# A change to a kernel

A Trainium2 kernel in raw Bass. Each change is traced through the code before it is run; then its result is given, and at the end why.

## The inputs

From the reference program:

~~~python
D_MODEL = 1024
BATCH = 1
SEQ = 256
DEPTH = 2
HEAD_DIM = 64
MIX_WIDTH = D_MODEL
N_HEADS_A = (MIX_WIDTH // 2) // (2 * HEAD_DIM)
DV_A = 2 * HEAD_DIM
N_HEADS_B = (MIX_WIDTH // 2) // HEAD_DIM
DILATED_PATTERNS = ((128, 1), (512, 4), (2048, 16))
N_HEADS_C = (MIX_WIDTH // 2) // HEAD_DIM
MOBA_BLOCK = 256
MOBA_TOPK = 3
MOBA_Q_CHUNK = 16
N_HEADS_D = (MIX_WIDTH // 2) // HEAD_DIM
FORGET_BIAS_INIT = 4.0
Q_BLOCK = 128
NUM_BUCKETS = 32
MAX_DISTANCE = 128
N_BIAS_HEADS = max(N_HEADS_A + N_HEADS_B, N_HEADS_C)
D_FF = -(-8 * D_MODEL // (3 * 256)) * 256
LN_EPS = 1e-5
DEEPNORM_ALPHA = (2 * DEPTH) ** 0.25
DEEPNORM_BETA = (8 * DEPTH) ** -0.25
ATTN_SCALE = HEAD_DIM ** -0.5
AB_SIZES = [N_HEADS_A * 2 * HEAD_DIM, N_HEADS_A * 2 * HEAD_DIM, N_HEADS_A * DV_A,
            N_HEADS_B * HEAD_DIM, N_HEADS_B * HEAD_DIM, N_HEADS_B * HEAD_DIM]
CD_SIZES = [N_HEADS_C * HEAD_DIM] * 3 + [N_HEADS_D * HEAD_DIM] * 3 + [N_HEADS_D]
IN_AB = sum(AB_SIZES)
NA_KH = 8
def setup_inputs(seed=0):
    out = dict(first_inputs(seed))
    for name, value in second_inputs(seed + 1).items():
        if name != "x":
            out[name + "_2"] = value
    return out
def setup_inputs(seed=0):
    import zlib
    import numpy as np
    out = dict(_drawn_inputs(seed))
    spreads = {}
    factors = {'b_ada': 3.955,
     'diff_subln_g': 8.0,
     'forget_b': 32.056,
     'b_ada_2': 2.797,
     'norm_g_2': 8.0,
     'qk_norm_g_2': 8.0,
     'na_rpb_2': 8.0,
     'wa_sink_2': 8.0}
    for name, (base, spread) in spreads.items():
        noise = np.random.default_rng([zlib.crc32(name.encode()), seed]).standard_normal(out[name].shape)
        drawn = base * np.exp(spread * noise) if base else spread * noise
        out[name] = jnp.asarray(drawn.astype(out[name].dtype))
    for name, factor in factors.items():
        out[name] = (out[name] * factor).astype(out[name].dtype)
    return out
~~~

## The kernel

This version passes the check below. Parts that the changes do not touch are left out, as marked.

~~~python
from contextlib import ExitStack
import numpy as np
import concourse.bass as bass
from concourse import mybir
F32 = mybir.dt.float32
F32R = mybir.dt.float32r
ALU = mybir.AluOpType
ACT = mybir.ActivationFunctionType
AX = mybir.AxisListType
P = 128
D = 1024
NT = D // P
T = 256
# ... lines 14 to 16 left out
HD = 64
# ... lines 18 to 24 left out
SCALE = HD ** -0.5
LAMBDA_INIT = 0.8 - 0.6
NA_H = 8
RPB_H, RPB_W = 15, 31
NEG = -1e30
BIAS_L = 384
# ... lines 31 to 34 left out
NA_ROWS, NA_WIDTH = 7, 128
NA_LINE = 2 * NA_H * NA_ROWS * NA_WIDTH
T5_COPIES = 16
def shape_constants():
# ... lines 39 to 42 left out
    half = np.arange(P) // HD
# ... lines 44 to 87 left out
    def __init__(self, sem, credit=0):
        self.sem, self.total, self.credit = sem, credit, credit
    def take(self, n):
        at = self.total
# ... lines 92 to 104 left out
def each(eng, lo, hi, unroll, body, chain=None, links=0):
    for s in range(lo, hi):
        body(At(None, s, 1, 1))
class Chain:
    def __init__(self, eng, sem):
        self.eng, self.sem, self.k, self.reg, self.per = eng, sem, 0, None, 0
# ... lines 111 to 119 left out
    def wait(self, k):
        self.eng.wait_ge(self.sem, self.reg * self.per + k if self.reg is not None else k)
    def link(self, ins):
        self.wait(self.mark(ins))
class Chunk:
    def __init__(self, n, kind, weight, k0, kt, c0, cw, order):
        self.n, self.kind, self.weight = n, kind, weight
# ... lines 127 to 131 left out
class Stage:
    def __init__(self, kind, *, ada=None, bias=None, bias_in=None, chunks=None, diff=None,
                 first=None, gain=None, gain_b=None, gate=None, groups=None, h_wait=None, half=None, hidden=None,
                 hi=None, host=None, items=None, koff=None, ktile=None, last_ln=None, layer=None, hosted=None,
                 mm=None, n=None, name=None, nblk=None, need=None, normed=None, o_wait=None, out=None, pairs=None,
                 q_in=None, qoff=None, qtile=None, ready=None, rmm=None, ro=None, root=None, rows=None, sums=None, scale=None,
                 shift=None, silu=None, sink=None, sq=None, steps=None, take=None, unroll=None, vblk=None,
                 vcol=None, vrow=None, vw=None, what=None, x=None, x_out=None, a32=None, halves=None, sub=None):
        self.kind, self.ada, self.bias, self.bias_in = kind, ada, bias, bias_in
        self.chunks, self.diff, self.first, self.gain, self.gain_b = chunks, diff, first, gain, gain_b
        self.gate, self.groups, self.h_wait, self.half, self.hidden = gate, groups, h_wait, half, hidden
        self.hi, self.host, self.items, self.koff, self.ktile = hi, host, items, koff, ktile
        self.last_ln, self.layer, self.hosted, self.mm, self.n = last_ln, layer, hosted, mm, n
        self.name, self.nblk, self.need, self.normed, self.o_wait, self.out = name, nblk, need, normed, o_wait, out
        self.pairs, self.q_in, self.qoff, self.qtile, self.ready = pairs, q_in, qoff, qtile, ready
        self.rmm, self.ro, self.root, self.rows, self.sums, self.scale = rmm, ro, root, rows, sums, scale
# ... lines 148 to 159 left out
        self.chunks, self.host, self.grp = chunks, host, grp
# ... lines 161 to 174 left out
def _build(nc, ctx, a, c, out):
    def sem(name):
        return ctx.enter_context(nc.semaphore(name))
    def sb(name, shape, dt=F32):
        return ctx.enter_context(nc.sbuf_tensor(name, shape, dt))
    X = sb("X", [P, NT, 2 * T])
# ... lines 181 to 188 left out
    ident = sb("ident", [P, P])
    ones = sb("ones", [P, P])
    head_sum = sb("head_sum", [P, 32])
    rotate = sb("rotate", [P, P])
    SILU_C = sb("silu_c", [P, 24])
    C_COLS = sb("c_cols", [P, 24])
# ... lines 195 to 197 left out
    E_COLS = sb("head_gain_cols", [P, 9])
# ... lines 199 to 202 left out
    SINK = sb("sink", [P, 16])
# ... lines 204 to 207 left out
    NSINK = sb("neg_sink", [P, 16])
    MX = sb("min_part", [P, 4])
    NM = sb("neg_max", [P, 4])
# ... lines 211 to 216 left out
    def region(name, shape, dt=F32, at=None):
        size = 4 * int(np.prod(shape[1:]))
        if at is None:
            at = used["at"]
            used["at"] = at + (size + 31) // 32 * 32
        return nc.alloc_sbuf_tensor_at(name, shape, dt, offset=at)
    AH = region("hidden_hi", [P, NF, 2 * T], F32R)
    AL = region("hidden_lo", [P, NF, 2 * T], F32R)
    used["at"] = base
    QB = region("q", [P, 8, 2 * T])
    KB = region("k", [P, 8, 2 * T])
    VB = region("v", [P, 4 * 640])
    PR = region("probs", [P, 4, 512])
    PT = region("probs_turned", [P, 4, 4, P])
    BT = region("bias", [P, 4096])
    o_at = used["at"]
    OF = region("o_diff", [P, 4, T])
    COS = region("cos", [P, T], at=o_at)
    SIN = region("sin", [P, T], at=o_at + 4 * T)
    dup = [region(f"dup{k}", [P, P], at=o_at + 8 * T + 4 * P * k) for k in range(2)]
    CAUSAL = region("causal", [P, T])
    NEIGH = region("neighbour", [P, T])
    WINDOW = region("window", [P, 2, T])
# ... lines 240 to 246 stand in the diff
    T5MASK = region("t5_mask", [N_T5, BIAS_L])
    T5ROW = region("t5_rows", [N_T5, BIAS_L])
    RPB = region("rpb_rows", [NA_H, 2, NA_ROWS, NA_WIDTH])
    LROW = region("lambda_rows", [P, 4, HD])
    LPROD = region("lambda_prod", [P, 2, HD])
    FRAW = region("forget_raw", [P, KC, 8])
    assert used["at"] <= nc.sbuf_usable_end
    OUTR = XIN
# ... lines 255 to 264 left out
    BANK = [ctx.enter_context(nc.psum_tensor(f"bank{b}", [P, 512], F32)) for b in range(8)]
    PAIR = [(BANK[0], BANK[1]), (BANK[2], BANK[3])]
    B_T, B_STAT, B_ADA = (BANK[4], BANK[5]), BANK[6], BANK[7]
    B_O = (BANK[6], BANK[7])
    t5_dram = nc.dram_tensor("t5_skew", (T5_COPIES, N_T5, BIAS_L), F32, kind="Internal").ap()
    na_lines = nc.dram_tensor("na_lines", (2 * NA_H, NA_ROWS * NA_WIDTH), F32, kind="Internal").ap()
    na_dram = nc.dram_tensor("na_skew", (64, NA_LINE), F32, kind="Internal").ap()
    landed = [sem(f"chunk_landed{i}") for i in range(RAW)]
    hi_done = sem("hi_done")
    lo_done = (sem("lo_done_even"), sem("lo_done_odd"))
    piece_used = Tally(sem("piece_used"), SPLIT)
    ada_used, ada_sum, ada_out = sem("ada_used"), sem("ada_sum"), sem("ada_out")
# ... lines 277 to 283 stand in the diff
    lam_sum, lam_exp = sem("lambda_sums"), sem("lambda_exp")
    h_ready = Tally(sem("h_ready"), 2)
    mod_src, mod_hi, mod_t2 = Tally(sem("mod_src")), Tally(sem("mod_hi")), Tally(sem("mod_t2"), 2)
    centred = Tally(sem("centred"))
    stat_in, stat_mm = Tally(sem("stat_in")), Tally(sem("stat_mm"), 2)
# ... lines 289 to 307 left out
    credited = [piece_used, ev_act, ev_dve, h_ready, mod_t2, act32, stat_mm, act_ready,
                 exp_done, copied, o_done, qn_read]
    CHUNKS, PIECES, GROUPS, ADA = [], [], [], []
    W = {"ada": [a["w_ada"][0], a["w_ada"][1], a["w_ada_2"][0], a["w_ada_2"][1]]}
# ... lines 312 to 314 left out
    def chunk(kind, w, k0, kt, c0, cw=CW, order=None):
        ch = Chunk(len(CHUNKS), kind, w, k0, kt, c0, cw, order)
# ... lines 317 to 334 left out
        m, at = ch.order
# ... lines 336 to 338 left out
        ch = chunk("a", view(W["ada"][m]), AK * (k % AG), AK, AW * (k // AG), AW, order=(m, k // AG))
# ... lines 340 to 346 left out
    ROUNDS = ((8, 9, 12), (10, 11, 4, 5), (6, 7, 0, 1), (2, 3))
# ... lines 348 to 363 left out
        kind = it.what[0]
# ... lines 365 to 371 left out
    def ada_run(n):
        add("ada", chunks=[ada_chunk() for _ in range(n)], hosted=len(ADA))
    def need(ada, last):
        n = sum(ADA_CHUNKS[:ada]) + D // CW * (last + 1)
        assert n <= len(ADA), (n, len(ADA))
        return n // AG
    def mod(kind, ada, shift, scale, n, gain=None, gain_b=None, last_ln=False):
        s = add(kind, ada=ada, shift=shift, scale=scale, n=n, gain=gain, gain_b=gain_b, last_ln=last_ln,
                need=None if last_ln else need(ada, max(shift, scale)))
        if kind != "mod":
# ... lines 382 to 388 left out
        if not last_ln:
            s.src = mod_src.take(8) if kind != "mod" else None
            s.hi, s.t2, s.h = (t.take(8) for t in (mod_hi, mod_t2, h_ready))
    def ffn(w_in, w_out, n, ada, gate, half, hosted, first):
        steps, host = [], hosted
        for s in range(NF // 2):
            g = chunk("g", view(w_in), 0, KC, CW * s)
            a1 = ada_chunk() if host and len(ADA) < sum(ADA_CHUNKS) else None
            u = chunk("g", view(w_in), 0, KC, DFF + CW * s)
            steps.append(Step(g=g, u=u, host=a1, gg=group("act"), ug=group("dve")))
        done = len(ADA) if steps[-1].host is None and host else None
# ... lines 400 to 402 left out
        for m in range(4):
            cs = [chunk("g", view(w_out), k, min(KC, NF - k), CW * m) for k in range(0, NF, KC)]
            groups.append(Rows(chunks=cs, host=ada_chunk() if steps[-1].host and m < 3 else None,
                               grp=group("dve")))
        add("proj", n=n, groups=groups, ada=ada, gate=gate, half=half, hidden=True, first=first,
            ready=act_ready.total, x_out=x_ready.take(1),
            need=need(ada, gate))
# ... lines 410 to 416 stand in the diff
    def qkv(w, items, n, hosted, q_n, layer):
        st = add("qkv", n=n, items=[], ready=h_ready.total, first=n == T, layer=layer)
        for c0, what in items:
# ... lines 420 to 426 left out
        st.done = ev_act.total
        if layer >= 2:
            st.sq, st.sums, st.root, st.rstd = qn_sq.take(13), qn_sums.take(13), qn_root.take(4), qn_rstd.take(4)
            st.rows = {t: q_n if t < 8 else n for t in range(13)}
# ... lines 431 to 436 left out
        st.hosted = len(ADA)
        state.update(q_in=st.done, normed=None, hosted=st.hosted)
    def heads(qtile, ktile, vcol, out, bias, sink=None, diff=False, nblk=lambda qt: 4, qoff=0, koff=0, vblk=0,
              vrow=640, vw=P):
        return [Half(n=0, p=p, qt=qt, nb=nblk(qt), q=qtile(p), k=ktile(p), qoff=qoff, koff=koff, vblk=vblk,
                     vcol=vcol(p), vw=vw, vrow=vrow, bias=bias and (lambda hh, p=p, qt=qt: bias(p, hh, qt)),
                     sink=None if sink is None else sink(p), diff=diff, out=out(p))
                for p in range(4) for qt in range(2)]
    def attention(halves, sub=None):
        s = add("attn", halves=halves, sub=sub, **state)
        s.bias_in = bias_in.total
        for n, h in enumerate(halves):
# ... lines 449 to 451 left out
            h.sk = sink_done.take(2) if h.sink is not None else None
# ... lines 453 to 456 left out
        for n, h in enumerate(halves):
# ... lines 458 to 460 left out
        at = 0
# ... lines 462 to 464 left out
    def causal_heads(q, k, vcol, out_tile, bias, diff=False):
        return heads(lambda p: q + p, lambda p: k + p, lambda p: vcol + P * p, lambda p: out_tile + p, bias,
                     diff=diff, nblk=lambda qt: qt + 1, vrow=D)
# ... lines 468 to 472 left out
    add("setup")
    ada_run(8)
    mod("mod", 0, 0, 1, T)
# ... lines 476 to 482 stand in the diff
    w_out(a["w_o"][0], T, 0, 2, True, 4)
    mod("ln", 0, 3, 4, T, gain=0, gain_b=32)
    ffn(a["w_ffn_in"][0], a["w_ffn_out"][0], T, 0, 5, False, True, True)
    mod("ln", 1, 0, 1, T, gain=8, gain_b=40)
# ... lines 487 to 493 stand in the diff
    FORGET = PLAN[-1].halves[8:]
    w_out(a["w_o"][1], T, 1, 2, True, 3)
    mod("ln", 1, 3, 4, T, gain=16, gain_b=48)
    ffn(a["w_ffn_in"][1], a["w_ffn_out"][1], T, 1, 5, False, True, True)
    mod("ln", 1, 0, 0, T, gain=24, gain_b=56, last_ln=True)
    for l in range(DEPTH):
        last = l == DEPTH - 1
        n = 2 * T
        mod("rms", 2 + l, 0, 1, n, gain=64 + 24 * l)
        ffn(a["w_ffn_up_2"][l, 0], a["w_ffn_down_2"][l, 0], n, 2 + l, 2, True, True, False)
        mod("rms", 2 + l, 3, 4, n, gain=64 + 24 * l + 8)
# ... lines 505 to 521 left out
        mod("rms", 2 + l, 6, 7, n2, gain=64 + 24 * l + 16)
        ffn(a["w_ffn_up_2"][l, 1], a["w_ffn_down_2"][l, 1], n2, 2 + l, 8, True, True, False)
    add("finish")
    assert len(ADA) == sum(ADA_CHUNKS), len(ADA)
# ... lines 526 to 533 left out
        ch = p.chunk
# ... lines 535 to 547 left out
    def wait_slot(eng, at, f):
        if f(at.u).n < RAW:
            return
        before = lambda s: CHUNKS[f(s).n - RAW]
        if before(at.u).kind == "g":
            wait_split(eng, at, lambda s: before(s).pieces[-2])
            if at.reg is not None:
                eng.sem_inc(sp_waited, 1)
# ... lines 556 to 558 left out
        if at.reg is not None:
            eng.sem_inc(sp_waited, 1)
# ... lines 561 to 563 left out
    def wait_apart(eng, on, value, count):
        eng.wait_ge(on, value)
        eng.sem_inc(count, 1)
    block = ctx.enter_context(nc.Block())
    @block.sync
    def _(sp):
        def load(at, f):
            ch = f(at.u)
            wait_slot(sp, at, f)
            src = ch.weight[:, ch.k0:ch.k0 + ch.kt, bass.ds(at(lambda s: f(s).c0), ch.cw)]
            sp.dma_start(raw_ap(ch.n, ch.kt, ch.cw), src).then_inc(landed[ch.n % RAW], 16)
# ... lines 575 to 586 left out
        def bias(s, part, parts):
# ... lines 588 to 593 left out
            if s.what == "t5":
                h0, n = s.rows
                tiles = [(CAUSAL[:, :], c["neg_causal"])]
                for r in range(0, P, T5_COPIES):
                    src = bass.AP(t5_dram.tensor, h0 * BIAS_L + P - 1 - r,
                                  [[N_T5 * BIAS_L - 1, T5_COPIES], [BIAS_L, n], [1, T]])
                    tiles.append((BT[r:r + T5_COPIES, 0:n * T].rearrange("p (h k) -> p h k", h=n), src))
            else:
                tiles, row = [], NA_ROWS * NA_WIDTH
                for q in range(4):
                    half, qt = q % 2, q // 2
                    for h in range(NA_H):
                        src = bass.AP(na_dram.tensor, (s.layer * NA_H + h) * row + (3 - q) * NA_WIDTH + 63,
                                      [[NA_LINE - 1, 64], [NA_WIDTH, 4], [1, 64]])
                        dst = BT[64 * half:64 * half + 64, 512 * h + T * qt:512 * h + T * qt + T]
                        tiles.append((dst.rearrange("p (i k) -> p i k", i=4), src))
                if part == 0:
                    for dst, src in ((SPREAD, c["head_spread"]), (COS[:, :], c["cos"]), (SIN[:, :], c["sin"]),
                                     (dup[0][:, :], c["dup0"]), (dup[1][:, :], c["dup1"])):
                        sp.dma_start(dst, src).then_inc(spread_in, 16)
                tiles += [(NEIGH[:, :], c["neg_neighbour"]), (WINDOW[:, :, :].rearrange("p q k -> p (q k)"), c["neg_window"])]
            for dst, src in tiles[len(tiles) * part // parts:len(tiles) * (part + 1) // parts]:
                sp.dma_start(dst, src).then_inc(bias_in.sem, 16)
        for s, after in zip(PLAN, PLAN[1:] + [None]):
# ... lines 618 to 641 left out
    def _(pool):
        chain = Chain(pool, pool_chain)
        def const(dst, src):
            pool.dma_start(dst, src).then_inc(const_in, 16)
        def setup():
            for t in credited:
                pool.sem_inc(t.sem, t.credit)
# ... lines 649 to 663 left out
            for l in range(2):
                src = RPB[:, l, :, :].rearrange("h i w -> h (i w)")
                pool.dma_start(na_lines[l * NA_H:(l + 1) * NA_H, :], src).then_inc(skew_out, 16)
            pool.dma_start(FRAW[:, :, :], view(a["w_in_cd"][0])[:, :, 3 * D:3 * D + 8]).then_inc(fg_in, 16)
# ... lines 668 to 689 left out
        for s in PLAN:
            if s.kind == "setup":
                setup()
            elif s.kind in ("mod", "ln", "rms") and not s.last_ln:
# ... lines 694 to 698 left out
                    pool.dma_start(sel, c["neg_select"].rearrange("h (a p) -> h a p", a=8)).then_inc(fg_sel, 16)
                pool.wait_ge(fg_cum, 2)
                pool.dma_start(CUMS[1], CUMS[0]).then_inc(fg_sel, 16)
# ... lines 702 to 707 stand in the diff
    def _(pe):
        closed, one = {"at": 0}, At(None, 0, 1, 1)
        def mm(o, w, x, start, stop):
# ... lines 711 to 715 left out
        def ada(at, f):
# ... lines 717 to 721 left out
        def sum_rows(g):
            nv = vectors(ADA[AG * g])
# ... lines 724 to 726 left out
            for j in range(AW // P):
                for v in range(nv):
                    ins = mm(B_ADA[:, j * nv + v:j * nv + v + 1],
                             ACC[:, g % 2, v, j * P:(j + 1) * P], ones[:, 0:1], True, True)
# ... lines 731 to 736 left out
        def features(at, f, grp, kt_all, k_base, xh, xl, n, width=2, left=None, ready=None, hook=None):
            ch = f(at.u)
            for i, pc in enumerate(ch.pieces):
# ... lines 740 to 766 left out
        def modulated(last):
            return lambda kk: pe.wait_ge(h_ready.sem, last - NT + kk + 1)
        def qk_norm(s, i, j):
            for what in QK_AT.get((i, j), ()):
# ... lines 771 to 779 left out
                elif kind in ("spread", "rope", "dup"):
                    pe.wait_ge(qn_read.sem, s.take[what] - 1)
                    o = B_T[s.take[what] % 2]
                    if kind == "spread":
# ... lines 784 to 786 left out
                        rows = slice(32 * k, 32 * k + 32)
# ... lines 788 to 795 left out
        def qkv(s):
            for i, it in enumerate(s.items):
# ... lines 798 to 817 left out
                if it.host:
                    ada(one, lambda _: it.host)
            if s.hosted:
                close(s.hosted)
        def ffn_in(s):
            def step(at, ready=None):
                wait_bank(at, lambda k: s.steps[k].gg)
                features(at, lambda k: s.steps[k].g, s.steps[at.u].gg, KC, 0, HH, HL, s.n, ready=ready)
                if s.steps[at.u].host:
                    ada(at, lambda k: s.steps[k].host)
# ... lines 828 to 833 left out
        def proj(s, norm):
            xh, xl, kt = (AH, AL, NF) if s.hidden else (HH, HL, NT)
# ... lines 836 to 840 left out
            def two(at):
                for b in range(2):
                    grp = lambda k: s.groups[2 * k + b]
                    wait_bank(at, lambda k: grp(k).grp)
                    for j in range(len(grp(0).chunks)):
                        features(at, lambda k: grp(k).chunks[j], grp(at.u).grp, kt, KC * j, xh, xl, s.n,
                                 ready=hidden if s.hidden and at.u == 0 and b == 0 else None)
                    if grp(at.u).host:
                        ada(at, lambda k: grp(k).host)
                    if b or at.u:
                        sums(norm, 2 * at.u + b - 1, s.groups[2 * at.u + b - 1].grp.done)
            for k in range(2):
                two(At(None, k, 1, 1))
# ... lines 854 to 860 stand in the diff
                ins = pe.transpose(BANK[0][:, at:at + n], r[:, :], ident[0:n, 0:n])
                at += n
# ... lines 863 to 878 stand in the diff
                    if done:
                        pe.wait_ge(ev_dve.sem, done)
                    ins = mm(B_STAT[:, 0:s.n], ones[:, :], X[:, t, 0:s.n], t == 0, t == NT - 1)
                    if t == NT - 1:
# ... lines 883 to 885 left out
        def squares(s, t, bank):
            pe.wait_ge(stat_in.sem, s.stat_in + t + 1)
            mm(bank[:, 0:s.n], ones[:, :], T1[:, t % 2, 0:s.n], t == 0, t == NT - 1).then_inc(stat_mm.sem, 1)
        def busy(n):
            for _ in range(n):
                mm(B_T[1][:, 0:P], ident[:, :], ones[:, :], True, True)
        def stats(s, before):
# ... lines 893 to 895 left out
                sums(s, m)
            if s.kind == "ln":
                busy(4)
# ... lines 899 to 904 stand in the diff
                nk, at = P * h.nb, h.qoff + P * h.qt
                forget = h in FORGET
                if h is FORGET[0]:
# ... lines 908 to 910 left out
                o = [BANK[2 * (h.n % 2) + hh] for hh in range(2)]
                for hh in range(2):
                    half = slice(HD * hh, HD * hh + HD)
                    ins = mm(o[hh][:, 0:nk], QB[half, h.q, at:at + P], KB[half, h.k, h.koff:h.koff + nk], True,
# ... lines 915 to 927 left out
            def turn(h):
                for k in range(h.slots):
# ... lines 930 to 932 left out
                    for hh in range(h.units) if h.slots == 1 else (k,):
                        pe.wait_ge(probs.sem, h.pb + hh + 1)
                        for b in range(h.nb):
                            ins = pe.transpose(bank[:, col:col + P], PR[:, 2 * (h.n % 2) + hh, P * b:P * b + P],
                                               ident[:, :])
# ... lines 938 to 953 left out
            def sub_sums():
                for j in range(2):
                    pe.wait_ge(sub_sq, j + 1)
                    pe.wait_ge(copied.sem, s.sub_cp + j - 1)
                    mm(B_T[(s.sub_cp + j) % 2][:, :], ones[:, :], T1[:, j, :], True, True).then_inc(sub_mm, 1)
            pe.wait_ge(ev_act.sem, s.q_in)
# ... lines 960 to 981 left out
        for before, s, after in zip([None] + PLAN, PLAN, PLAN[1:] + [None]):
            if s.kind == "setup":
                setup()
            elif s.kind == "ada":
                for ch in s.chunks:
                    ada(one, lambda _, ch=ch: ch)
# ... lines 988 to 1001 left out
    def _(act):
        chain = Chain(act, act_chain)
        late = list(range(SPLIT))
        one = At(None, 0, 1, 1)
        def split(at, f):
# ... lines 1007 to 1010 left out
            act.activation(WH[:, p.g % SPLIT, 0:p.kt * CW].rearrange("p (t n) -> p t n", n=CW),
                           raw_ap(ch.n, ch.kt, CW)[:, p.k0:p.k0 + p.kt, :], ACT.Copy).then_inc(hi_done, 1)
        def flush():
            while late:
                g = late.pop(0)
                split(one, lambda _: PIECES[g])
        def used(at, f):
            act.wait_ge(piece_used.sem, at(lambda s: f(s).g + SPLIT + 1))
# ... lines 1019 to 1030 stand in the diff
            rows(ROWS[3][32:64, :], a["ln_b"].rearrange("l j (t p) -> (l j t) p", p=P))
            rows(ROWS[3][64:112, :], a["norm_g_2"].rearrange("l j (t p) -> (l j t) p", p=P))
# ... lines 1033 to 1055 stand in the diff
        def squares(s, m, done):
            if s.kind == "rms":
                act.wait_ge(ev_dve.sem, done)
                for t in (2 * m, 2 * m + 1):
                    square(s, t)
        def stats(s, before):
            act.wait_ge(x_ready.sem, s.x)
            for t in range(6 if s.kind == "rms" and before.kind == "proj" else 0, NT):
# ... lines 1064 to 1066 left out
            act.wait_ge(stat_mm.sem, s.stat + NT)
            bank, eps = (B_T[0], EPS[:, 0:1]) if s.kind == "ln" else (B_STAT, EPS[:, 1:2])
            act.activation(RB[:, 0:s.n], bank[:, 0:s.n], ACT.Sqrt, bias=eps, scale=1.0 / D).then_inc(rstd_sq.sem, 1)
        def modulate(s):
            act.wait_ge(ada_out, s.need)
            ad = AD[s.ada]
            def tile(at):
                par, t = at.u % 2, at(lambda k: k)
                if s.kind != "mod":
                    act.wait_ge(mod_src.sem, at(lambda k: s.src + k + 1))
                wait_apart(act, h_ready.sem, at(lambda k: s.h + k - 1), act_waited)
                for v in range(s.n // T):
                    cols = slice(v * T, v * T + T)
                    src = T1[:, par, cols] if s.kind == "rms" else \
                        X[:, bass.ds(t, 1), cols].rearrange("p o n -> p (o n)")
                    sc = GS[:, bass.ds(t, 1), v] if s.kind == "rms" else ad[:, bass.ds(at(lambda k: 8 * s.scale + k), 1), v]
                    sh = ad[:, bass.ds(at(lambda k: 8 * s.shift + k), 1), v]
                    ins = act.activation(T2[:, par, cols], src, ACT.Identity, bias=sh, scale=sc)
                ins.then_inc(mod_t2.sem, 1)
            each(act, 0, 8, 2, tile)
        def qk_squares(s, it):
            pair = PAIR[it.grp.n % 2]
            for j, t in enumerate(item_tiles(it)):
                (r, k), w = place(t), s.rows[t]
# ... lines 1091 to 1093 left out
        def qk_roots(s, i, j):
            for kind, r in QK_AT.get((i, j), ()):
                if kind == "sums":
                    rows = slice(0, 32 * len(ROUNDS[r]))
# ... lines 1098 to 1102 left out
        def qkv(s):
            if s.layer == 0:
                act.wait_ge(skew_out, 48)
            for i, it in enumerate(s.items):
# ... lines 1107 to 1115 left out
                if kind in "qk":
                    dst, t = (QB if kind == "q" else KB), it.what[1]
# ... lines 1118 to 1133 left out
                ins.then_inc(ev_act.sem, 1)
        def ffn_in(s):
            n = s.n
            def hidden_hi(at):
                t = at(lambda k: 2 * k)
                wait_apart(act, act32.sem, at(lambda k: s.a32 + k + 1), act_waited)
                act.activation(AH[:, bass.ds(t, 2), 0:n], T2[:, :, 0:n], ACT.Copy).then_inc(act_hi.sem, 1)
            def step(at):
# ... lines 1142 to 1147 left out
                act.activation(T1[:, 1, 0:n], PAIR[gg.n % 2][1][:, 0:n], ACT.Silu).then_inc(silu_g.sem, 1)
                act.wait_ge(silu_g.sem, at(lambda k: s.silu + k + 1))
                act.sem_inc(ev_act.sem, 1)
# ... lines 1151 to 1168 left out
        def attn(s):
# ... lines 1170 to 1186 left out
            def copy(h):
                for k in range(h.slots):
# ... lines 1189 to 1195 left out
                    act.activation(PT[:, slot % 4, 0:nb, :], bank[:, 0:P * nb].rearrange("p (b n) -> p b n", n=P),
                                   ACT.Copy).then_inc(copied.sem, 1)
# ... lines 1198 to 1202 left out
            def sub_roots():
# ... lines 1204 to 1209 left out
                act.sem_inc(sub_rt, 1)
            exp(hs[0])
            for i, h in enumerate(hs):
# ... lines 1213 to 1219 left out
        for before, s, after in zip([None] + PLAN, PLAN, PLAN[1:] + [None]):
            if s.kind == "setup":
                setup()
            elif s.kind == "ada":
                flush()
            elif s.kind in ("mod", "ln", "rms"):
                if s.kind != "mod":
# ... lines 1227 to 1232 stand in the diff
                ffn_in(s)
            elif s.kind == "proj":
                proj(s, after)
            elif s.kind == "attn":
                attn(s)
            elif s.kind == "finish":
                for b in (0, 2):
                    act.wait_ge(out_mm, b + 1)
                    act.activation(OUTR[:, b // 2, 0:512], BANK[b][:, :], ACT.Copy).then_inc(out_cp, 1)
    @block.vector
    def _(dve):
        chain = Chain(dve, dve_chain)
# ... lines 1245 to 1249 left out
        def flush():
            while late:
                g = late.pop(0)
                split(one, lambda _: PIECES[g])
        def used(at, f):
            dve.wait_ge(piece_used.sem, at(lambda s: f(s).g + SPLIT + 1))
        def ada(at, f, part=0, parts=1):
# ... lines 1257 to 1265 left out
            for k in range(AK * part // parts, AK * (part + 1) // parts):
                for v in range(nv):
                    acc = ACC[:, g % 2, v, :]
                    i = first + k if ch.order[0] < 2 else 8 + 2 * (first + k) + v
                    if first + k == 0:
                        ins = dve.tensor_scalar(acc, w[:, k, :], SILU_C[:, i:i + 1], None, ALU.mult)
                    else:
                        chain.wait(closed["acc"][v])
                        ins = dve.scalar_tensor_tensor(out=acc, in0=w[:, k, :], scalar=SILU_C[:, i:i + 1], in1=acc,
                                                       op0=ALU.mult, op1=ALU.add)
                    closed["acc"][v] = chain.mark(ins)
            if part == parts - 1:
                chain.wait(closed["acc"][nv - 1])
                dve.sem_inc(ada_used, 1)
        def ahead_of(at, f, host=None, hook=None):
            n = len(f(at.u).pieces)
            for i in range(n):
                ahead(at, lambda k: f(k).pieces[i], split, late)
                if host:
                    ada(at, host, i, n)
# ... lines 1286 to 1291 left out
        def columns(g):
            m, at = ADA[AG * g].order
            nv, n = vectors(ADA[AG * g]), AW // P
# ... lines 1295 to 1297 left out
            if nv == 2:
                b = b[:, :, None].broadcast_to([P, n, 2])
                o, i = AD[m][:, n * at:n * at + n, :], B_ADA[:, 0:2 * n].rearrange("p (c v) -> p c v", v=2)
            else:
                o, i = AD[m][:, n * at:n * at + n, 0], B_ADA[:, 0:n]
            dve.tensor_tensor(o, i, b, ALU.add).then_inc(ada_out, 1)
        def setup():
            dve.memset(ZERO[:, :], 0.0)
# ... lines 1306 to 1332 stand in the diff
            chain.link(dve.tensor_tensor(LPROD[:, :, :], pairs[:, :, 0, :], pairs[:, :, 1, :], ALU.mult))
            dve.tensor_reduce(LAM[:, 0:2], LPROD[:, :, :], AX.X, ALU.add).then_inc(lam_sum, 1)
            dve.wait_ge(lam_exp, 1)
            ins = dve.scalar_tensor_tensor(out=LAM[:, 4:5], in0=LAM[:, 3:4], scalar=LAMBDA_INIT, in1=LAM[:, 2:3],
                                           op0=ALU.subtract, op1=ALU.subtract)
            chain.link(ins)
            dve.wait_ge(fg_hi, 1)
# ... lines 1340 to 1346 stand in the diff
            n, ad = s.n, AD[s.ada]
            rms = s.kind == "rms"
            if rms:
                nv = n // T
                g = G_COLS[:, s.gain:s.gain + 8][:, :, None].broadcast_to([P, 8, nv])
                chain.link(dve.tensor_tensor(GS[:, :, 0:nv], ad[:, 8 * s.scale:8 * s.scale + 8, 0:nv], g, ALU.mult))
            if s.kind == "ln":
                dve.wait_ge(mean_mm.sem, s.mean + 1)
                for t in range(NT):
                    dve.scalar_tensor_tensor(out=X[:, t, 0:n], in0=B_STAT[:, 0:n], scalar=-1.0 / D, in1=X[:, t, 0:n],
                                             op0=ALU.mult, op1=ALU.add).then_inc(centred.sem, 1)
                dve.wait_ge(centred.sem, s.cen + NT)
            if s.kind != "mod":
                dve.wait_ge(rstd_sq.sem, s.rstd + 1)
                chain.link(dve.reciprocal(RB[:, 0:n], RB[:, 0:n]))
            linked = s.kind == "ln"
            def tile(at):
                par, t = at.u % 2, at(lambda k: k)
                x = flat(X[:, bass.ds(t, 1), 0:n])
                if s.kind != "mod":
                    if not s.last_ln:
                        dve.wait_ge(mod_t2.sem, at(lambda k: s.t2 + k - 1))
                    ins = dve.tensor_tensor(T1[:, par, 0:n], x, RB[:, 0:n], ALU.mult)
                    if rms:
                        ins.then_inc(mod_src.sem, 1)
                    else:
                        chain.link(ins)
                        ins = dve.tensor_scalar(x, T1[:, par, 0:n],
                                                G_COLS[:, bass.ds(at(lambda k: s.gain + k), 1)],
                                                G_COLS[:, bass.ds(at(lambda k: s.gain_b + k), 1)], ALU.mult, ALU.add)
                        if s.last_ln:
                            return
                        ins.then_inc(mod_src.sem, 1)
                    dve.wait_ge(mod_src.sem, at(lambda k: s.src + k + 1))
                for v in range(n // T):
                    cols = slice(v * T, v * T + T)
                    src = T1[:, par, cols] if rms else flat(X[:, bass.ds(t, 1), cols])
# ... lines 1384 to 1390 left out
        def ffn_in(s):
            n = s.n
            def step(at):
# ... lines 1394 to 1403 left out
                dve.sem_inc(ev_dve.sem, 1)
# ... lines 1405 to 1407 left out
        def proj(s):
            n, ad = s.n, AD[s.ada]
            dve.wait_ge(ada_out, s.need)
            for m, g in enumerate(s.groups):
# ... lines 1412 to 1434 left out
                dve.sem_inc(g.grp.tally.sem, 1)
            dve.sem_inc(x_ready.sem, 1)
# ... lines 1437 to 1448 left out
        def forget_cum():
# ... lines 1450 to 1455 left out
            chain.link(dve.drain())
# ... lines 1457 to 1460 left out
            dve.tensor_scalar(NCUM[0], CUM[0], -1.0, None, ALU.mult).then_inc(fg_cum, 1)
        def qk_norm(s, i, j):
            for what in QK_AT.get((i, j), ()):
                kind, t = what
                if kind == "recip":
                    rows = slice(0, 32 * len(ROUNDS[t]))
                    dve.wait_ge(qn_root.sem, s.root + t + 1)
                    dve.reciprocal(RB[rows, :], RB[rows, :]).then_inc(qn_rstd.sem, 1)
# ... lines 1469 to 1490 left out
        def attn(s):
            dve.wait_ge(bias_in.sem, s.bias_in)
            hs = s.halves
            def maxima(h):
# ... lines 1495 to 1497 left out
                for hh in range(2) if free else ():
                    j = first + hh
                    dve.wait_ge(scores.sem, h.u + hh + 1)
                    o, src = (MX if h.bias else NM)[:, j:j + 1], BANK[j][:, free]
# ... lines 1502 to 1511 left out
                for hh in range(2) if h.bias else ():
                    j, w = first + hh, min(nk, T)
                    if free:
                        chain.wait(marks[hh])
# ... lines 1516 to 1520 left out
            def row_scale(h):
# ... lines 1522 to 1528 left out
                if h.diff:
                    p1 = PR[:, first + 1, 0:nk]
                    dve.tensor_scalar(p1, p1, RI[:, first + 1:first + 2], LAM[:, 4:5], ALU.mult, ALU.mult
                                      ).then_inc(second.sem, 1)
                else:
                    for hh in range(2):
                        p0 = PR[:, first + hh, 0:nk]
                        dve.tensor_scalar(p0, p0, RI[:, first + hh:first + hh + 1], None, ALU.mult
                                          ).then_inc(probs.sem, 1)
            def join(h):
                first, nk = 2 * (h.n % 2), P * h.nb
                dve.wait_ge(second.sem, h.second + 1)
                dve.scalar_tensor_tensor(out=PR[:, first, 0:nk], in0=PR[:, first, 0:nk], scalar=RI[:, first:first + 1],
                                         in1=PR[:, first + 1, 0:nk], op0=ALU.mult, op1=ALU.add).then_inc(probs.sem, 1)
            def take(h, pair):
# ... lines 1544 to 1547 left out
                else:
                    hi, lo = HH[:, h.out, h.qoff:h.qoff + T], HL[:, h.out, h.qoff:h.qoff + T]
                    chain.link(dve.tensor_copy(hi, o))
# ... lines 1551 to 1553 left out
            for i, h in enumerate(hs):
# ... lines 1555 to 1563 left out
            take(hs[-1], (len(hs) - 1) // 2)
        for s in PLAN:
            if s.kind == "setup":
                setup()
# ... lines 1568 to 1581 stand in the diff
                        forget_cum()
                        continue
                    ahead_of(one, lambda _: it.chunk, (lambda _: it.host) if it.host else None,
                             (lambda j: qk_norm(s, i, j)) if s.layer >= 2 else None)
# ... lines 1586 to 1593 left out
            elif s.kind == "finish":
                for b in (1, 3):
                    dve.wait_ge(out_mm, b + 1)
                    dve.tensor_copy(OUTR[:, b // 2, 512:1024], BANK[b][:, :]).then_inc(out_cp, 1)
_INS = ["x", "c", "rel_bias", "w_ada", "b_ada", "ln_g", "ln_b", "w_in_ab", "diff_lambda", "diff_subln_g",
        "w_in_cd", "forget_b", "w_o", "w_ffn_in", "w_ffn_out", "c_2", "ctx_2", "c_ctx_2", "w_ada_2", "b_ada_2",
        "norm_g_2", "w_ffn_up_2", "w_ffn_down_2", "w_in_2", "w_out_2", "qk_norm_g_2", "na_rpb_2", "wa_sink_2"]
def kernel(**inputs):
# ... lines 1602 to 1613 left out
    out = nc.dram_tensor("out_0_dram", (1, T, D), F32, kind="ExternalOutput").ap()
# ... lines 1615 to 1617 left out
~~~

## The check

Each version is built for the chip and then run in the instruction-level simulator with its race detector on. The run must end, and the outputs must be finite and agree with the reference within bounds. A version can fail by a data race, a semaphore race, a deadlock, NaN or inf, wrong values, a read of memory that it has not written, or a refusal by the build. The simulator fills memory that was never written with NaN and refuses most reads of bytes that still belong to an earlier tile.

## Change 1, to the kernel above

~~~diff
--- before.py
+++ after.py
@@ -240,7 +240,6 @@
     assert used["at"] <= nc.sbuf_usable_end and base + 2 * NF * 2 * T * 4 <= nc.sbuf_usable_end
     used["at"] = base
     XIN = region("x_rows", [P, 2, D])
-    CIN = region("ctx_rows", [P, 2, D])
     ROWS = [region(f"rows{k}", [n, P]) for k, n in enumerate((120, 72, 72, 112, 9))]
     ONEHOT = region("onehot", [32, BIAS_L])
     TABLE = region("table", [32, N_T5])
@@ -277,7 +276,8 @@
     ev_act, ev_dve = Tally(sem("evac_act"), 2), Tally(sem("evac_dve"), 2)
     const_in, rows_in, setup_mm = sem("const_in"), sem("rows_in"), sem("setup_mm")
     tokens_in = sem("tokens_in")
-    TURN_BANKS = (3, 4, 5, 6, 1, 0, 3, 4)
+    cond_in, ctx_in, ctx_mm, ctx_done = sem("cond_in"), sem("ctx_in"), sem("ctx_turned"), sem("ctx_done")
+    TURN_BANKS = (3, 4, 5, 6)
     setup_act, t5_rows, region_free = sem("x_turned"), sem("t5_rows_ready"), sem("lambda_done")
     skew_out, skew_src, na_out = sem("skew_out"), sem("skew_src"), sem("na_out")
     silu_done, cols_done = sem("silu_done"), sem("cols_done")
@@ -410,7 +410,7 @@
     def w_out(w, n, ada, gate, first, hosted):
         groups = [Rows(chunks=[chunk("g", view(w), 0, KC, CW * m)], host=ada_chunk() if m < hosted else None,
                        grp=group("dve")) for m in range(4)]
-        all_hosted = len(ADA) if ada == 3 else None
+        all_hosted = len(ADA) if ada in (0, 3) else None
         add("proj", hosted=all_hosted, n=n, groups=groups, ada=ada, gate=gate, half=False, hidden=False, first=first,
             ready=o_done.total, x_out=x_ready.take(1),
             need=need(ada, gate))
@@ -476,7 +476,7 @@
     qkv(a["w_in_ab"][0],
         [(0, ("q", 0)), (256, ("q", 2)), (512, ("k", 0)), (768, ("k", 2)), (1024, ("v", 0)), (1280, ("v", 256)),
          (1536, ("q", 4)), (1792, ("q", 6)), (2048, ("k", 4)), (2304, ("k", 6)), (2560, ("v", 512)),
-         (2816, ("v", 768))], T, 10, T, 0)
+         (2816, ("v", 768))], T, 8, T, 0)
     add("bias", what="t5", rows=(0, 12), take=bias_in.take(16 * 9))
     attention(causal_heads(0, 0, 0, 0, t5(lambda p, hh: p), diff=True)
               + causal_heads(4, 4, 512, 4, t5(lambda p, hh: 4 + 2 * p + hh)), sub=(10, 11, 12))
@@ -487,7 +487,7 @@
     qkv(a["w_in_cd"][0],
         [(0, ("q", 0)), (256, ("q", 2)), (3072, ("forget",)), (512, ("k", 0)), (768, ("k", 2)), (1024, ("v", 0)),
          (1280, ("v", 256)), (1536, ("q", 4)), (1792, ("q", 6)), (2048, ("k", 4)), (2304, ("k", 6)),
-         (2560, ("v", 512)), (2816, ("v", 768))], T, 8, T, 1)
+         (2560, ("v", 512)), (2816, ("v", 768))], T, 10, T, 1)
     add("bias", what="t5", rows=(12, 8), take=bias_in.take(16 * 9))
     attention(causal_heads(0, 0, 0, 0, t5(lambda p, hh: 2 * p + hh))
               + causal_heads(4, 4, 512, 4, lambda p, hh, qt: CAUSAL[:, T - P * (qt + 1):T]))
@@ -702,6 +702,11 @@
             elif s.kind == "attn":
                 if s.sub:
                     pool.wait_ge(skew_out, 48)
+                    pool.wait_ge(ev_act.sem, s.q_in)
+                    for q in range(2):
+                        pool.dma_start(X[:, 4 * q:4 * q + 4, T:2 * T],
+                                       a["ctx_2"][0, P * q:P * q + P, :].rearrange("p (t n) -> p t n", t=4)
+                                       ).then_inc(ctx_in, 16)
                     pool.dma_start(na_dram, na_lines.rearrange("h w -> (h w)").rearrange("(o n) -> o n", o=1)
                                    .broadcast_to([64, NA_LINE])).then_inc(na_out, 16)
     @block.tensor
@@ -854,7 +859,9 @@
             if s.hosted:
                 close(s.hosted)
         def setup():
-            pe.wait_ge(rows_in, 16 * 14)
+            pe.wait_ge(cond_in, 16 * 4)
+            pe.transpose(B_ADA[:, 0:24], ROWS[0][0:24, :], ident[0:24, 0:24]).then_inc(setup_mm, 1)
+            pe.wait_ge(rows_in, 16 * 10)
             at = 0
             for r in ROWS:
                 n = r.shape[0]
@@ -863,16 +870,20 @@
             ins.then_inc(setup_mm, 1)
             pe.wait_ge(const_in, 16 * 9)
             mm(BANK[2][0:N_T5, 0:BIAS_L], TABLE[:, :], ONEHOT[:, :], True, True).then_inc(setup_mm, 1)
-            pe.wait_ge(tokens_in, 32)
-            for i, b in enumerate(TURN_BANKS):
-                src, k = (XIN, CIN)[i // 4], i % 4
-                if i >= 4:
-                    pe.wait_ge(setup_act, i - 3)
+            pe.wait_ge(tokens_in, 16)
+            for k, b in enumerate(TURN_BANKS):
                 for t in range(2):
                     for q in range(2):
                         ins = pe.transpose(BANK[b][:, T * t + P * q:T * t + P * q + P],
-                                           src[:, q, P * (2 * k + t):P * (2 * k + t + 1)], ident[:, :])
+                                           XIN[:, q, P * (2 * k + t):P * (2 * k + t + 1)], ident[:, :])
                 ins.then_inc(setup_mm, 1)
+        def context():
+            pe.wait_ge(ctx_in, 32)
+            for f in range(NT):
+                for q in range(2):
+                    ins = pe.transpose(BANK[f // 2][:, T * (f % 2) + P * q:T * (f % 2) + P * q + P],
+                                       X[:, 4 * q + f // 2, T + P * (f % 2):T + P * (f % 2) + P], ident[:, :])
+            ins.then_inc(ctx_mm, 1)
         def sums(s, m, done=None):
             for t in (2 * m, 2 * m + 1):
                 if s.kind == "ln":
@@ -899,6 +910,8 @@
                 for t in range(NT):
                     squares(s, t, B_T[0])
                     busy(1)
+            if s.last_ln:
+                context()
             busy(22 if s.kind == "rms" else 12)
         def attn(s):
             def score(h):
@@ -1019,12 +1032,19 @@
         def rows(dst, src):
             act.dma_start(dst, src).then_inc(rows_in, 16)
         def setup():
-            rows(ROWS[0][0:8, :], a["c"].rearrange("a (t p) -> (a t) p", p=P))
-            rows(ROWS[0][8:16, :], a["c_2"].rearrange("a (t p) -> (a t) p", p=P))
-            rows(ROWS[0][16:24, :], a["c_ctx_2"].rearrange("(t p) -> t p", p=P))
+            cond = [(ROWS[0][0:8, :], a["c"].rearrange("a (t p) -> (a t) p", p=P)),
+                    (ROWS[0][8:16, :], a["c_2"].rearrange("a (t p) -> (a t) p", p=P)),
+                    (ROWS[0][16:24, :], a["c_ctx_2"].rearrange("(t p) -> t p", p=P)), (ident[:, :], c["ident"])]
+            for dst, src in cond:
+                act.dma_start(dst, src).then_inc(cond_in, 16)
+            rows(ones[:, :], c["ones"])
             rows(ROWS[0][24:120, :], a["b_ada"].rearrange("l (t p) -> (l t) p", p=P))
-            rows(ident[:, :], c["ident"])
-            rows(ones[:, :], c["ones"])
+            act.wait_ge(cols_done, 1)
+            act.activation(SILU_C[:, 0:8], C_COLS[:, 0:8], ACT.Silu)
+            pairs = SILU_C[:, 8:24].rearrange("p (t v) -> p t v", v=2)
+            for v in range(2):
+                ins = act.activation(pairs[:, :, v], C_COLS[:, 8 + 8 * v:16 + 8 * v], ACT.Silu)
+            ins.then_inc(silu_done, 1)
             for l in range(2):
                 rows(ROWS[1 + l][:, :], a["b_ada_2"][l].rearrange("(t p) -> t p", p=P))
             rows(ROWS[3][0:32, :], a["ln_g"].rearrange("l j (t p) -> (l j t) p", p=P))
@@ -1033,23 +1053,22 @@
             rows(ROWS[4][0:1, :], a["diff_subln_g"])
             for hf in range(2):
                 rows(ROWS[4][1:9, hf * HD:(hf + 1) * HD], a["qk_norm_g_2"].rearrange("l j d -> (l j) d"))
-            for dst, src in ((XIN, a["x"]), (CIN, a["ctx_2"])):
-                act.dma_start(dst[:, :, :], src.rearrange("a (q p) d -> p (a q) d", p=P)).then_inc(tokens_in, 16)
-            act.wait_ge(cols_done, 1)
-            act.activation(SILU_C[:, 0:8], C_COLS[:, 0:8], ACT.Silu)
-            pairs = SILU_C[:, 8:24].rearrange("p (t v) -> p t v", v=2)
-            for v in range(2):
-                ins = act.activation(pairs[:, :, v], C_COLS[:, 8 + 8 * v:16 + 8 * v], ACT.Silu)
-            ins.then_inc(silu_done, 1)
-            for i, b in enumerate(TURN_BANKS):
-                act.wait_ge(setup_mm, 3 + i)
-                half = (i // 4) * T
-                act.activation(X[:, 2 * (i % 4):2 * (i % 4) + 2, half:half + T],
-                               BANK[b][:, :].rearrange("p (t n) -> p t n", t=2), ACT.Copy).then_inc(setup_act, 1)
+            act.dma_start(XIN[:, :, :], a["x"].rearrange("a (q p) d -> p (a q) d", p=P)).then_inc(tokens_in, 16)
+            for k, b in enumerate(TURN_BANKS):
+                act.wait_ge(setup_mm, 4 + k)
+                act.activation(X[:, 2 * k:2 * k + 2, 0:T], BANK[b][:, :].rearrange("p (t n) -> p t n", t=2),
+                               ACT.Copy).then_inc(setup_act, 1)
+        def lambdas():
             act.wait_ge(lam_sum, 1)
             act.activation(LAM[:, 2:4], LAM[:, 0:2], ACT.Exp).then_inc(lam_exp, 1)
             act.wait_ge(fg_in, 16)
             act.activation(FH[:, :, :], FRAW[:, :, :], ACT.Copy).then_inc(fg_hi, 1)
+        def context():
+            act.wait_ge(ctx_mm, 1)
+            for b in range(4):
+                act.activation(X[:, 2 * b:2 * b + 2, T:2 * T], BANK[b][:, :].rearrange("p (t n) -> p t n", t=2),
+                               ACT.Copy).then_inc(ctx_done, 1)
+            act.wait_ge(ctx_done, 4)
         def square(s, t):
             act.wait_ge(stat_mm.sem, s.stat + t - 1)
             act.activation(T1[:, t % 2, 0:s.n], X[:, t, 0:s.n], ACT.Square).then_inc(stat_in.sem, 1)
@@ -1227,6 +1246,10 @@
                     stats(s, before)
                 if not s.last_ln:
                     modulate(s)
+                else:
+                    context()
+                if s.kind == "mod":
+                    lambdas()
             elif s.kind == "qkv":
                 qkv(s)
             elif s.kind == "ffn_in":
@@ -1306,27 +1329,26 @@
             dve.memset(EPS[:, 0:1], LN_EPS)
             dve.memset(EPS[:, 1:2], NORM_EPS)
             dve.wait_ge(setup_mm, 1)
-            at = 0
+            dve.tensor_copy(C_COLS[:, :], B_ADA[:, 0:24]).then_inc(cols_done, 1)
+            dve.wait_ge(silu_done, 1)
+        def parameters():
+            dve.wait_ge(setup_mm, 2)
             b0 = BANK[0]
-            dve.tensor_copy(C_COLS[:, :], b0[:, 0:24])
             dve.tensor_copy(B1[:, :, :], b0[:, 24:120].rearrange("p (l n) -> p l n", l=2))
             dve.tensor_copy(B2[:, :, :], b0[:, 120:264].rearrange("p (l n) -> p l n", l=2))
             dve.tensor_copy(G_COLS[:, :], b0[:, 264:376])
             chain.link(dve.tensor_copy(E_COLS[:, :], b0[:, 376:385]))
-            dve.sem_inc(cols_done, 1)
             for j in (1, 2, 4, 5):
                 dve.tensor_scalar(B1[:, :, 8 * j:8 * j + 8], B1[:, :, 8 * j:8 * j + 8], 1.0, None, ALU.add)
             for j in (1, 4, 7):
                 dve.tensor_scalar(B2[:, :, 8 * j:8 * j + 8], B2[:, :, 8 * j:8 * j + 8], 1.0, None, ALU.add)
             dve.tensor_scalar(E_COLS[:, 0:1], E_COLS[:, 0:1], 1.0 - LAMBDA_INIT, None, ALU.mult)
             for k in (1, 3, 5, 7):
-                ins = dve.tensor_scalar(E_COLS[:, k:k + 1], E_COLS[:, k:k + 1], -SCALE, None, ALU.mult)
+                dve.tensor_scalar(E_COLS[:, k:k + 1], E_COLS[:, k:k + 1], -SCALE, None, ALU.mult)
             dve.wait_ge(const_in, 16 * 9)
-            ins = dve.tensor_scalar(NSINK[:, :], SINK[:, :], -1.0, None, ALU.mult)
-            chain.link(ins)
-            dve.wait_ge(silu_done, 1)
+            chain.link(dve.tensor_scalar(NSINK[:, :], SINK[:, :], -1.0, None, ALU.mult))
         def lambdas():
-            dve.wait_ge(setup_mm, 2)
+            dve.wait_ge(setup_mm, 3)
             dve.scalar_tensor_tensor(out=T5ROW[:, :], in0=BANK[2][0:N_T5, 0:BIAS_L], scalar=-1.0, in1=T5MASK[:, :],
                                      op0=ALU.mult, op1=ALU.add).then_inc(t5_rows, 1)
             pairs = LROW[:, :, :].rearrange("p (a b) d -> p a b d", b=2)
@@ -1340,7 +1362,6 @@
             dve.tensor_tensor(FL[:, :, :], FRAW[:, :, :], FH[:, :, :].bitcast(F32), ALU.subtract).then_inc(fg_lo, 1)
             dve.wait_ge(fg_lo, 1)
             dve.sem_inc(region_free, 1)
-            dve.wait_ge(setup_act, 8)
         def flat(ap):
             return ap.rearrange("p o n -> p (o n)")
         def norm(s):
@@ -1568,14 +1589,17 @@
             elif s.kind == "ada":
                 for ch in s.chunks:
                     ada(one, lambda _, ch=ch: ch)
-                    if ch is s.chunks[3]:
-                        lambdas()
+                    if ch is s.chunks[1]:
+                        parameters()
+                flush()
                 close(s.hosted)
-                flush()
+                dve.wait_ge(setup_act, 4)
             elif s.kind in ("mod", "ln", "rms"):
                 if s.need:
                     dve.wait_ge(ada_out, s.need)
                 norm(s)
+                if s.kind == "mod":
+                    lambdas()
             elif s.kind == "qkv":
                 for i, it in enumerate(s.items):
                     if it.what[0] == "forget":
~~~

### Trace

1. The diff in order.
- `CIN` is removed, so every later setup region moves down 8 KiB.
- Semaphores `cond_in, ctx_in, ctx_mm, ctx_done` are new, and `TURN_BANKS` becomes (3, 4, 5, 6).
- `w_out` gets `all_hosted` for ada 0 too. Hosted counts in the two `qkv` calls change 10 to 8 and 8 to 10.
- Pool loads `ctx_2` into `X[:, :, T:2T]` during the first attention.
- PE transposes the conditioning rows into `B_ADA` first, turns only `XIN`, and gains `context()` in the last LN.
- ACT reorders setup, and gains `lambdas()` and `context()`.
- DVE splits setup into `setup` and `parameters`, and keeps `lambdas`. The last now runs after the first `mod`, and `flush` precedes `close`.

2. Setup counts. `cond_in` receives four DMAs, so 64. `rows_in` receives ones 1, b_ada 1, b_ada_2 2, ln_g 1, ln_b 1, norm_g 1, subln 1, qk 2: ten, and PE waits `16 * 10`. `setup_mm` goes 1 (conditioning), 2 (rows), 3 (table), 4 to 7 (tokens). DVE waits 1, 2 and 3, and ACT waits `4 + k` for k = 0..3. `tokens_in` gets one DMA and 16 is awaited. All counts agree.

3. Can setup lock? ACT issues the conditioning loads, ones and b_ada, then waits `cols_done`. That needs DVE's copy, which needs `setup_mm` 1, which needs only `cond_in`. Then ACT issues the other rows, on which PE's second wait depends. DVE waits `silu_done`, issued before those rows. No cycle.

4. Who writes what PE reads? `ident` is inside `cond`, so it is there for the 24-row transpose. The second transpose of `ROWS[0]` reads rows 0:24 (covered by `cond_in`) and 24:120 (covered by `rows_in`). `ones` is under `rows_in`. `B_ADA` is bank 7, outside the turn banks. DVE's read of it precedes every `ada_used` increment in DVE order, and the row sums follow those.

5. Are the parameters ready for `columns`? `parameters()` runs after `chunks[1]`. `need(0, 1)` is 8 chunks divided by AG. The body of DVE `ada` that calls `columns` is left out; the old place of `lambdas`, after `chunks[3]`, tells nothing sure. A group cannot close before its AG chunks are accumulated, and the first close that is printed follows the loop. Nothing shown reads `B1` early.

6. ADA counts. Old: 8 + 10 + 4 = 22 at the first LN. New: 8 + 8 + 4 = 20, while `mod("ln", 0, 3, 4)` needs 4 × 5 = 20 chunks. That is exact, so the final group must be closed without a later chunk. `all_hosted = len(ADA) if ada in (0, 3) else None` gives 20, and PE's `proj` ends `if s.hosted: close(s.hosted)`. The DVE side in `proj` is left out, but ada 3 uses the same field. Layer 0 FFN adds 11 and 3, giving 34 against a need of 32 for the next LN. Layer 1 then has 34 + 9 = 43, since the `forget` item hosts none, and the 3 of `w_out` make 46, while `need(1, 4)` is 24 + 20 = 44. After `w_out` both versions stand at 46, so the final assert is unchanged.

7. Context staging. Pool writes `X[:, 4q:4q+4, T:2T]` with row block q, feature 256t + n in slice t. PE's feature tile f reads slice `4*q + f // 2` at offset `P * (f % 2)`: f = 0 gives slice 0 offset 0, f = 3 gives slice 1 offset 128, f = 7 with q = 1 gives slice 7 offset 128. The output is bank `f // 2`, columns `T * (f % 2) + P * q`, and ACT copies bank b to tiles 2b and 2b+1. The mapping is right. Does the in-place copy destroy unread data? `ctx_mm` increments on the last transpose, and the tensor engine's page states matmuls complete in program order, so all reads are finished. Loading waits `ctx_in` 32, both DMAs in full.

8. Does anyone touch X's upper half earlier? The first half of the plan has n = T and slices `X[:, t, 0:n]`. The first 2T reader is `rms`, where ACT squares follow `act.wait_ge(ctx_done, 4)` in its own order. DVE's product waits `rstd_sq`, posted by ACT later still.

9. Banks 0 to 3 during `context()`. The last projection's groups were evacuated by DVE before X was complete; the mean depends on all of it, and `squares` waits on `stat_in` before `context()` starts. The next FFN writes those banks only after `h_ready`, which follows ACT's copies. `busy` uses bank 5.

10. Setup regions against `QB`/`KB`, since `lambdas` is late. Offsets now: XIN 0, ROWS 8192, ONEHOT 10752, TABLE 12288, T5MASK 12384, T5ROW 13920, RPB 15456, LROW 22624, LPROD 23648, FRAW 24160. ACT writes QB and KB. It passes `lam_sum` in its own `lambdas()` first, after DVE read T5MASK and LROW, and `skew_out` 48 covers T5ROW and RPB. FRAW lies in KB tile 3's upper half (23552 to 24576), which layer 0 does not write. Closed.

11. Bank 2 is subtler. DVE reads `BANK[2]` for T5ROW after `norm(s)`. Group 0 uses banks 0 and 1; group 1 uses `PAIR[1]`, bank 2 included, and has no bank wait. Is group 1 ordered behind the read? Its weight pieces need `hi_done`. Pieces past the first SPLIT are split by ACT after its wait on `lam_sum`, which comes after the T5ROW read on DVE. That orders group 1 if chunk 0 holds at least SPLIT pieces. SPLIT and pieces per chunk are left out. In time, the read is one short instruction right after the last `mod_hi`, while group 0 runs many matmuls. It remains open but is not shown unordered.

12. Other banks and waits. Bank 0 is read in `parameters`, before `norm`. Banks 3 to 6 are read by ACT, and DVE's `wait_ge(setup_act, 4)` replaces the removed 8 before `norm`. DVE `lambdas` waits `lam_exp`, and ACT reaches it after `modulate`, whose `h_ready` Pool posts; DVE's own part in it is already issued by then. `flush` before `close` depends only on ACT's own flush.

13. Weighing: counts, addressing and phases close. The riskiest new access is the late `BANK[2]` read, held by `act.wait_ge(lam_sum, 1)` before further splits; should the first pieces reach into chunk 1, that wait alone would not order it. The forecast is a pass, with that reservation.

Verdict before the run: it passes the check (chance of passing: 64 in 100).

### Result

The version passed the check. It also gave the right result on a Trainium2 chip.

## Why change 1 passed

A near version failed with a data race:

~~~text
RaceCondition: Single-core race (core 0)
READ(X) without proper synchronization with prior op WRITE(X) which is Activation instruction #698, but this READ is only synchronized with Activation instructions through #697.
Prior Instruction I-20405 : ACT Activation wait:S[ctx_turned]>=1 out=[dt.float32@X_set+256:[[4096, 128], [512, 2], [1, 256]]] in=[dt.float32@bank0_set:[[512, 128], [1, 512]], 0, 1, 0] func=ActivationFunctionType.Copy 
Current Instruction I-20411 : ACT Activation wait:S[stat_mm]>=33 out=[dt.float32@tmp1_set:[[1024, 128], [1, 512]]] in=[dt.float32@X_set:[[4096, 128], [1, 512]], 0, 1, 0] func=ActivationFunctionType.Square  update:S[stat_in]++1
~~~

From that version to this one:

~~~diff
--- before.py
+++ after.py
@@ -1068,5 +1068,6 @@
             for b in range(4):
                 act.activation(X[:, 2 * b:2 * b + 2, T:2 * T], BANK[b][:, :].rearrange("p (t n) -> p t n", t=2),
-                               ACT.Copy)
+                               ACT.Copy).then_inc(ctx_done, 1)
+            act.wait_ge(ctx_done, 4)
         def square(s, t):
             act.wait_ge(stat_mm.sem, s.stat + t - 1)
~~~

The easiest place to break is the context half of `X`. ACT's `context()` copies banks 0 to 3 into `X[:, 2 * b:2 * b + 2, T:2 * T]`. The next stage, `rms` with n = 2T, then has the same engine square `X[:, t, 0:s.n]`, which takes in those columns. Issue order on ACT does not satisfy the detector. This version posts `.then_inc(ctx_done, 1)` on each of the four copies and stops at `act.wait_ge(ctx_done, 4)` before any square.

The near version lacks exactly those two pieces. Its message names the pair: I-20405 is the b = 0 copy (bank0, `X_set+256`, two tiles of 256 columns, waiting on `ctx_turned`). I-20411 is the 512-wide `Square` of tile 0 into `tmp1`. The square waits on `stat_mm`, and is synchronised with Activation instructions through #697, while the copy is #698.

The rule: a read after a write on one engine needs a wait that covers the write, or an explicit drain between them. The Trainium skill's Vector engine page measures stale same-engine reads on VectorE, and one on ScalarE for an accumulator output used as `scale`. For this ACT copy and square it gives no measurement, and the near version on a chip is not run.

Around it, `ctx_in` 32 covers both loads, and `ctx_mm` sits on the last transpose.

The trace in hindsight. The forecast was right. Step 8 decided it: it named `act.wait_ge(ctx_done, 4)` as what separates the copies from the squares, the very line the near version lacks. The ten `rows_in` DMAs, the 20 chunks needed at the first LN, the 44 needed in layer 1 and the byte offsets up to FRAW all recount. Steps 4, 5, 6, 11 and 12 leaned on left-out lines (PE's wait before the row sums, the DVE `ada` body, the close in DVE `proj`, SPLIT, `split`). The clean run settles their doubts for this program: no race was reported on `BANK[2]`, and the parameters were ready. Why group 1 is ordered behind that read is still not shown by printed lines.

To carry over. When a change makes one engine write a buffer and a later stage on that same engine read it, check for a completion semaphore that covers every one of the writes and is awaited before the first read, or for an explicit drain between them; queue order alone does not pass the race detector.
